# A change to a kernel

A Trainium2 kernel in Tile for eight cores. Each change is traced through the code before it is run; then its result is given, and at the end why.

## The reference

~~~python
import math
import jax, jax.numpy as jnp
from jax import lax
import numpy as np
D_MODEL = 1024
BATCH = 1
SEQ = 256
DEPTH = 1
POOL_WIDTH = D_MODEL // 2
POOL_WINDOWS = (2, 4, 8, 16)
N_POOL_GROUPS = 4
POOL_GROUP = POOL_WIDTH // N_POOL_GROUPS
HEAD_DIM = 64
N_Q_HEADS = (D_MODEL // 2) // HEAD_DIM
N_KV_HEADS = N_Q_HEADS // 4
Q_PER_KV = N_Q_HEADS // N_KV_HEADS
ATTN_WIDTH = N_Q_HEADS * HEAD_DIM
KV_WIDTH = N_KV_HEADS * HEAD_DIM
WINDOW = 128
BLOCK = 128
N_BUCKETS = 32
MAX_DISTANCE = 128
N_EXPERTS = 32
TOP_K = 4
D_FF = D_MODEL
SWIGLU_LIMIT = 7.0
SWIGLU_ALPHA = 1.702
RMS_EPS = 1e-5
IN_WIDTH = POOL_WIDTH + ATTN_WIDTH + 2 * KV_WIDTH + 2 * D_MODEL
SPLITS = (POOL_WIDTH,
          POOL_WIDTH + ATTN_WIDTH,
          POOL_WIDTH + ATTN_WIDTH + KV_WIDTH,
          POOL_WIDTH + ATTN_WIDTH + 2 * KV_WIDTH,
          POOL_WIDTH + ATTN_WIDTH + 2 * KV_WIDTH + D_MODEL)
kernel_name = "hybrid_pool_swa_sink_moe"
def rmsnorm(x, g):
    xf = x.astype(jnp.float32)
    y = xf * lax.rsqrt(jnp.mean(xf * xf, axis=-1, keepdims=True) + RMS_EPS)
    return (y * g.astype(jnp.float32)).astype(x.dtype)
def t5_bucket(dist):
    max_exact = N_BUCKETS // 2
    d = np.maximum(dist, 1).astype(np.float32)
    large = max_exact + (np.log(d / max_exact) / math.log(MAX_DISTANCE / max_exact)
                         * (N_BUCKETS - max_exact)).astype(np.int32)
    large = np.minimum(large, N_BUCKETS - 1)
    return np.where(dist < max_exact, dist, large).astype(np.int32)
def multiscale_pool(u, pool_w, pool_scale):
    B, S, _ = u.shape
    ug = u.reshape(B, S, N_POOL_GROUPS, POOL_GROUP).astype(jnp.float32)
    cs = jnp.cumsum(ug, axis=1)
    cs0 = jnp.pad(cs, ((0, 0), (1, 0), (0, 0), (0, 0)))
    pos = jnp.arange(1, S + 1, dtype=jnp.float32)
    means = []
    for g, w in enumerate(POOL_WINDOWS):
        lo = jnp.pad(cs0[:, :S + 1 - w, g], ((0, 0), (w - 1, 0), (0, 0)))
        cnt = jnp.minimum(pos, float(w))[None, :, None]
        means.append((cs[:, :, g] - lo) / cnt)
    z = (jnp.stack(means, axis=2) - ug).astype(u.dtype)
    z = jnp.einsum('bsgc,gcd->bsgd', z, pool_w)
    return z.reshape(B, S, POOL_WIDTH) * pool_scale
def sliding_window_attention(q, k, v, sinks, rel_bias):
    B, S, _ = q.shape
    nb = S // BLOCK
    qb = q.reshape(B, nb, BLOCK, N_KV_HEADS, Q_PER_KV, HEAD_DIM)
    k4 = k.reshape(B, S, N_KV_HEADS, HEAD_DIM)
    v4 = v.reshape(B, S, N_KV_HEADS, HEAD_DIM)
    pad = ((0, 0), (BLOCK, 0), (0, 0), (0, 0))
    kp, vp = jnp.pad(k4, pad), jnp.pad(v4, pad)
    blk = (B, nb, BLOCK, N_KV_HEADS, HEAD_DIM)
    kb = jnp.concatenate([kp[:, :S].reshape(blk), k4.reshape(blk)], axis=2)
    vb = jnp.concatenate([vp[:, :S].reshape(blk), v4.reshape(blk)], axis=2)
    qi = np.arange(BLOCK)[:, None]
    kj = np.arange(2 * BLOCK)[None, :]
    dist = BLOCK + qi - kj
    in_band = (dist >= 0) & (dist < WINDOW)
    bucket = t5_bucket(np.clip(dist, 0, None))
    bias = jnp.transpose(rel_bias[bucket].astype(jnp.float32), (2, 0, 1))
    bias = bias.reshape(N_KV_HEADS, Q_PER_KV, BLOCK, 2 * BLOCK)
    kpos = (np.arange(nb)[:, None, None] - 1) * BLOCK + kj[None]
    mask = in_band[None] & (kpos >= 0)
    scores = jnp.einsum('bnqhgd,bnkhd->bnhgqk', qb, kb,
                        preferred_element_type=jnp.float32) * (HEAD_DIM ** -0.5)
    scores = jnp.where(mask[None, :, None, None], scores + bias[None, None], -1e30)
    sink = jnp.broadcast_to(sinks.astype(jnp.float32).reshape(1, 1, N_KV_HEADS, Q_PER_KV, 1, 1),
                            scores.shape[:-1] + (1,))
    probs = jax.nn.softmax(jnp.concatenate([scores, sink], axis=-1), axis=-1)[..., :-1]
    out = jnp.einsum('bnhgqk,bnkhd->bnqhgd', probs.astype(v.dtype), vb)
    return out.reshape(B, S, ATTN_WIDTH)
def clamped_swiglu(hu):
    glu, lin = hu[..., ::2], hu[..., 1::2]
    glu = jnp.minimum(glu, SWIGLU_LIMIT)
    lin = jnp.clip(lin, -SWIGLU_LIMIT, SWIGLU_LIMIT)
    return glu * jax.nn.sigmoid(SWIGLU_ALPHA * glu) * (lin + 1.0)
def moe(h, w_router, b_router, w_up, b_up, w_down, b_down):
    B, S, D = h.shape
    t = h.reshape(-1, D)
    logits = (t @ w_router + b_router).astype(jnp.float32)
    top_vals, top_idx = lax.top_k(logits, TOP_K)
    top_w = jax.nn.softmax(top_vals, axis=-1)
    gates = jnp.einsum('tk,tke->te', top_w, jax.nn.one_hot(top_idx, N_EXPERTS, dtype=jnp.float32))
    out = jnp.zeros((t.shape[0], D), jnp.float32)
    for e in range(N_EXPERTS):
        act = clamped_swiglu(t @ w_up[e] + b_up[e])
        out = out + gates[:, e:e + 1] * (act @ w_down[e] + b_down[e]).astype(jnp.float32)
    return out.astype(h.dtype).reshape(B, S, D)
def setup_float32(seed: int = 0) -> dict:
    key = jax.random.key(0)
    ks = jax.random.split(key, 20)
    f32 = jnp.float32
    n = lambda k, shape, s: jax.random.normal(k, shape, f32) * s
    return {
        "x": n(ks[0], (BATCH, SEQ, D_MODEL), 1.0),
        "norm1_g": 1.0 + n(ks[1], (DEPTH, D_MODEL), 0.02),
        "w_in": n(ks[2], (DEPTH, D_MODEL, IN_WIDTH), D_MODEL ** -0.5),
        "pool_w": n(ks[3], (DEPTH, N_POOL_GROUPS, POOL_GROUP, POOL_GROUP), POOL_GROUP ** -0.5),
        "pool_scale": 1.0 + n(ks[4], (DEPTH, POOL_WIDTH), 0.02),
        "w_pool_proj": n(ks[5], (DEPTH, POOL_WIDTH, D_MODEL), POOL_WIDTH ** -0.5),
        "sinks": n(ks[6], (DEPTH, N_Q_HEADS), 1.0),
        "w_attn_proj": n(ks[7], (DEPTH, ATTN_WIDTH, D_MODEL), ATTN_WIDTH ** -0.5),
        "w_out": n(ks[8], (DEPTH, D_MODEL, D_MODEL), D_MODEL ** -0.5),
        "norm2_g": 1.0 + n(ks[9], (DEPTH, D_MODEL), 0.02),
        "w_router": n(ks[10], (DEPTH, D_MODEL, N_EXPERTS), D_MODEL ** -0.5),
        "b_router": n(ks[11], (DEPTH, N_EXPERTS), 0.01),
        "w_up": n(ks[12], (DEPTH, N_EXPERTS, D_MODEL, 2 * D_FF), D_MODEL ** -0.5),
        "b_up": n(ks[13], (DEPTH, N_EXPERTS, 2 * D_FF), 0.01),
        "w_down": n(ks[14], (DEPTH, N_EXPERTS, D_FF, D_MODEL), D_FF ** -0.5),
        "b_down": n(ks[15], (DEPTH, N_EXPERTS, D_MODEL), 0.01),
        "rel_bias": n(ks[16], (N_BUCKETS, N_Q_HEADS), 0.5),
        "final_g": 1.0 + n(ks[17], (D_MODEL,), 0.02),
    }
def reference_float32(x, norm1_g, w_in, pool_w, pool_scale, w_pool_proj, sinks, w_attn_proj, w_out,
              norm2_g, w_router, b_router, w_up, b_up, w_down, b_down, rel_bias, final_g):
    for l in range(DEPTH):
        h = rmsnorm(x, norm1_g[l])
        u, q, k, v, g_pool, g_attn = jnp.split(h @ w_in[l], SPLITS, axis=-1)
        y_pool = multiscale_pool(u, pool_w[l], pool_scale[l]) @ w_pool_proj[l]
        y_attn = sliding_window_attention(q, k, v, sinks[l], rel_bias) @ w_attn_proj[l]
        mixed = jax.nn.sigmoid(g_pool) * y_pool + jax.nn.sigmoid(g_attn) * y_attn
        x = x + mixed @ w_out[l]
        x = x + moe(rmsnorm(x, norm2_g[l]), w_router[l], b_router[l], w_up[l], b_up[l],
                    w_down[l], b_down[l])
    return rmsnorm(x, final_g)
_drawn_inputs = setup_float32
def setup_float32(seed=0):
    import zlib
    import numpy as np
    out = dict(_drawn_inputs(seed))
    spreads = {}
    factors = {'sinks': 2.829, 'b_up': 8.0, 'b_down': 8.0, 'final_g': 2.871}
    for name, (base, spread) in spreads.items():
        noise = np.random.default_rng([zlib.crc32(name.encode()), seed]).standard_normal(out[name].shape)
        drawn = base * np.exp(spread * noise) if base else spread * noise
        out[name] = __import__('jax').numpy.asarray(drawn.astype(out[name].dtype))
    for name, factor in factors.items():
        out[name] = (out[name] * factor).astype(out[name].dtype)
    return out
def setup_inputs():
    return {k: jnp.asarray(v).astype(jnp.bfloat16) for k, v in setup_float32(0).items()}
def reference(**inputs):
    out = reference_float32(**{k: v.astype(jnp.float32) for k, v in inputs.items()})
    return jax.tree.map(lambda v: v.astype(jnp.bfloat16), out)
~~~

## The kernel

This version passes the check below. Lines that stand in the diff are not repeated here, as marked.

~~~python
import math
import numpy as np
import ml_dtypes
from concourse import mybir, bass
G8 = [list(range(8))]
C = ("core_a", "core_b", "hbm")
AF = mybir.ActivationFunctionType
OP = mybir.AluOpType
BF = mybir.dt.bfloat16
F32 = mybir.dt.float32
AX = mybir.AxisListType
def input_shard_spec():
    return {
        "w_up": (None, C, None, None),
        "w_down": (None, C, None, None),
        "b_up": (None, C, None),
        "b_down": (None, C, None),
        "w_attn_proj": (None, None, C),
        "w_pool_proj": (None, None, C),
        "w_out": (None, C, None),
    }
def t5_bucket(dist):
    d = np.maximum(dist, 1).astype(np.float32)
    large = 16 + (np.log(d / 16) / math.log(128 / 16) * 16).astype(np.int32)
    large = np.minimum(large, 31)
    return np.where(dist < 16, dist, large).astype(np.int32)
def constants():
    onehot = np.zeros((33, 384), np.float32)
    for i in range(384):
        if 128 <= i <= 255:
            onehot[t5_bucket(np.array([255 - i]))[0], i] = 1.0
        else:
            onehot[32, i] = 1.0
    band = np.zeros((4, 256, 256), np.float32)
    for g, w in enumerate((2, 4, 8, 16)):
        for s in range(256):
            lo = max(0, s - w + 1)
# ... lines 38 to 50 stand in the diff
    sb = tc.alloc_tile_pool(name="sb", bufs=1)
    wpool = tc.alloc_tile_pool(name="wp", bufs=8)
    wk = tc.alloc_tile_pool(name="wk", bufs=2)
    ps = tc.alloc_tile_pool(name="ps", bufs=4, space=bass.MemoryType.PSUM)
    tags = ["bk", "acc"]
    def bank(shape, dt=F32):
# ... lines 57 to 76 stand in the diff
        t = st([128, 128], BF, name)
        nc.gpsimd.affine_select(t[:], ones[:], pattern, op, 0.0, base=base, channel_multiplier=mul)
        return t[:]
    mhalf = st([128, 1], F32, "mhalf")
    nc.gpsimd.memset(mhalf[:], -0.5)
# ... lines 82 to 89 stand in the diff
    nc.sync.dma_start(out=wA[:, :, 0:64], in_=wv[:, :, bass.ds(pid * 64 + 512, 64)])
    nc.sync.dma_start(out=wA[:, :, 64:128], in_=wv[:, :, bass.ds((pid // 4) * 64 + 1024, 64)])
    nc.sync.dma_start(out=wA[:, :, 128:192], in_=wv[:, :, bass.ds((pid // 4) * 64 + 1152, 64)])
    nc.sync.dma_start(out=wA[:, :, 192:256], in_=wv[:, :, bass.ds(pid * 64, 64)])
    rows = st([12, 128], BF, "rows")
    nc.scalar.dma_start(out=rows[0:8, :], in_=ins["norm1_g"][0].rearrange("(j p) -> j p", p=128))
    nc.scalar.dma_start(out=rows[8:12, :], in_=ins["pool_scale"][0].rearrange("(g d) -> g d", d=128))
# ... lines 97 to 103 stand in the diff
    wo = st([128, 1024], BF, "wo")
# ... lines 105 to 111 stand in the diff
    stream = []
    def piece(out_, in_):
        d = nc.sync.dma_start(out=out_, in_=in_)
        depth = 3 if len(stream) < 12 else 4
        if len(stream) >= depth:
            tc.add_manual_dep(d.ins, stream[-depth].ins.name, mybir.DependencyInfo(mybir.DependencyClass.Sync, mybir.DependencyReason.DATA), reason="throttle")
        stream.append(d)
# ... lines 119 to 125 stand in the diff
            nc.sync.dma_start(out=pw[:], in_=ins["pool_w"][0].rearrange("g (p k) d -> (g p) k d", k=4))
        if n == 4:
            nc.sync.dma_start(out=wpp[:], in_=ins["w_pool_proj"][0].rearrange("(g d) f -> d g f", d=128))
        if n == 5:
# ... lines 130 to 146 stand in the diff
                after(4 * h + k + 1)
            halves.append(t)
        wu.append(halves)
    def load_down(e):
        t = wpool.tile([128, 8, 1024], BF, name="w", tag="w")
        wdv = wd_d[e].rearrange("(j p) f -> p j f", p=128)
        for k in range(4):
            if e == 3 and k == 3:
                for q in range(2):
                    js = slice(4 * q, 4 * q + 4)
                    piece(t[:, js, 768:1024], wdv[:, js, 768:1024])
            elif e < 3:
                for q in range(2):
                    piece(t[:, 2 * k + q, :], wdv[:, 2 * k + q, :])
            else:
# ... lines 162 to 168 stand in the diff
    load_up(3)
# ... lines 170 to 176 stand in the diff
    iota1t = st([128, 2, 64], BF, "iota1")
    nc.gpsimd.iota(iota1t[:], [[0, 2], [1, 64]], base=1, channel_multiplier=0, allow_small_or_imprecise_dtypes=True)
    iota1 = iota1t[:].rearrange("p a b -> p (a b)")
    identf = st([128, 128], F32, "identf")
    nc.gpsimd.tensor_copy(identf[:], ident)
    quad = st([128, 4, 32], F32, "quad")
    nc.gpsimd.tensor_add(quad[:, 0, :], identf[:, 0:32], identf[:, 32:64])
    nc.gpsimd.tensor_add(quad[:, 1, :], identf[:, 64:96], identf[:, 96:128])
    nc.gpsimd.tensor_add(quad[:, 0, :], quad[:, 0, :], quad[:, 1, :])
    for c in range(1, 4):
        nc.gpsimd.tensor_copy(quad[:, c, :], quad[:, 0, :])
    sel = st([4, 4, 128], BF, "sel")
    nc.gpsimd.tensor_copy(sel[:], ident[0:4, 0:4].unsqueeze(2).to_broadcast([4, 4, 128]))
    sel2 = st([4, 4, 128], BF, "sel2")
# ... lines 191 to 206 stand in the diff
    ssq = st([128, 2], F32, "ssq")
    xn = st([128, 2, 1024], BF, "xn")
    rs1 = st([128, 2], F32, "rs1")
    hT = st([128, 8, 256], BF, "hT")
    cols = st([128, 12], BF, "cols")
    tp = bank([128, 12], BF)
    nc.tensor.transpose(tp[:], rows[:], ident[0:12, 0:12])
    nc.vector.tensor_copy(cols[:], tp[:])
    g1, psc = cols[:, 0:8], cols[:, 8:12]
    for b in range(2):
        nc.scalar.activation(xn[:, b, :], xs[:, b, :], AF.Square, accum_out=ssq[:, b : b + 1])
        nc.vector.tensor_scalar(rs1[:, b : b + 1], ssq[:, b : b + 1], 1.0 / 1024, 1e-5, OP.mult, OP.add)
        nc.gpsimd.tensor_tensor(rs1[:, b : b + 1], rs1[:, b : b + 1], mhalf[:], OP.pow)
        nc.vector.tensor_scalar(xn[:, b, :], xs[:, b, :], rs1[:, b : b + 1], None, OP.mult)
        tp = bank([128, 8, 128], BF)
        for j in range(8):
            nc.tensor.transpose(tp[:, j, :], xn[:, b, j * 128 : (j + 1) * 128], ident)
        nc.vector.tensor_tensor(hT[:, :, b * 128 : (b + 1) * 128], tp[:], g1.unsqueeze(2).to_broadcast([128, 8, 128]), OP.mult)
    qk = st([64, 2, 256], BF, "qk")
    qp = bank([64, 2, 256])
    for i in range(2):
        for j in range(8):
            nc.tensor.matmul(qp[:, i, :], wA[:, j, i * 64 : i * 64 + 64], hT[:, j, :], start=(j == 0), stop=(j == 7))
    nc.vector.tensor_scalar(qk[:, 0, :], qp[:, 0, :], 0.125, None, OP.mult)
    nc.scalar.copy(qk[:, 1, :], qp[:, 1, :])
    vu = st([128, 2, 128], BF, "vu")
    vp = bank([128, 2, 128])
    for b in range(2):
        for j in range(8):
# ... lines 236 to 242 stand in the diff
    nc.vector.tensor_reduce(nmx[:, 0:1], sp[:, 0:129], AX.X, OP.max, negate=True)
    nc.vector.tensor_reduce(nmx[:, 1:2], sp[:, 129:386], AX.X, OP.max, negate=True)
    pe = st([128, 386], BF, "pe")
    den = st([128, 2], F32, "den")
    nc.scalar.activation(pe[:, 0:129], sp[:, 0:129], AF.Exp, bias=nmx[:, 0:1], accum_out=den[:, 0:1])
    nc.scalar.activation(pe[:, 129:386], sp[:, 129:386], AF.Exp, bias=nmx[:, 1:2], accum_out=den[:, 1:2])
    rden = st([128, 2], F32, "rden")
    nc.vector.reciprocal(rden[:], den[:])
    pn = st([128, 3, 128], BF, "pn")
    nc.vector.tensor_scalar(pn[:, 0, :], pe[:, 0:128], rden[:, 0:1], None, OP.mult)
    nc.vector.tensor_scalar(pn[:, 1:3, :].rearrange("p a b -> p (a b)"), pe[:, 129:385], rden[:, 1:2], None, OP.mult)
    tp = bank([128, 3, 128], BF)
    for i in range(3):
        nc.tensor.transpose(tp[:, i, :], pn[:, i, :], ident)
# ... lines 257 to 264 stand in the diff
    azs = st([128, 256], BF, "azs")
    nc.vector.tensor_copy(azs[:], az[:])
    G1 = st([128, 8, 256], BF, "G1")
    def exchange(stream, dst, src, **kw):
        with tc.collective(replica_groups=G8, shared_outs=[dst], sems=1, stream=stream) as cc:
            (r,) = cc.sems
            inc = cc.remote_dma_broadcast_einops(dst, src, remote_sem=r, **kw)
            cc.wait_inc(r, inc, acquire=[dst])
    exchange("s0", G1[:], azs[:], repeat="R p f -> S p R f")
    th = st([128, 2, 256], F32, "th")
    gp = bank([128, 2, 256])
    for i in range(2):
        for j in range(8):
            nc.tensor.matmul(gp[:, i, :], wG[:, j, i * 128 : i * 128 + 128], hT[:, j, :], start=(j == 0), stop=(j == 7))
    nc.scalar.activation(th[:], gp[:], AF.Tanh, scale=0.5)
    tp = bank([128, 4, 128], BF)
    for k in range(4):
        nc.tensor.transpose(tp[:, k, :], pw[:, k, :], ident)
    pwT = st([128, 128, 4], BF, "pwT")
    for k in range(4):
        nc.vector.tensor_tensor(pwT[:, :, k].rearrange("d (g p) -> d g p", g=4), tp[:, k, :].rearrange("d (g p) -> d g p", g=4), psc.unsqueeze(2).to_broadcast([128, 4, 32]), OP.mult)
    M = st([128, 8, 128], BF, "M")
    for h in range(2):
        mp = bank([128, 4, 128])
        for k in range(4):
            c = 4 * h + k
            nc.tensor.matmul(mp[64:128, k, :], pwT[:, c * 16 : c * 16 + 16, :].rearrange("d p k -> d (p k)"), wpp[:, c // 2, :], start=True, stop=True)
        nc.scalar.copy(M[64:128, 4 * h : 4 * h + 4, :], mp[64:128])
    ya = bank([128, 256])
    yp = bank([128, 256])
    for c in range(8):
        nc.tensor.matmul(ya[:], wap[:, c, :], G1[0:64, c, :], start=(c == 0), stop=(c == 7))
        nc.tensor.matmul(yp[:], M[64:128, c, :], G1[64:128, c, :], start=(c == 0), stop=(c == 7))
    m1 = st([128, 256], F32, "m1")
    m2 = st([128, 256], F32, "m2")
    mx = st([128, 256], BF, "mx")
    nc.vector.scalar_tensor_tensor(m1[:], th[:, 0, :], 1.0, yp[:], OP.add, OP.mult)
# ... lines 302 to 309 stand in the diff
    bu = st([4, 2048], BF, "bu")
    bd = st([4, 1024], BF, "bd")
    nc.gpsimd.dma_start(out=bu[:], in_=ins["b_up"][0])
    nc.gpsimd.dma_start(out=bd[:], in_=ins["b_down"][0])
    wpart = st([128, 4, 2, 256], BF, "wpart")
    for a in range(2):
        for n in range(2):
            pb = bank([128, 512])
            nc.tensor.matmul(pb[:], mx[:, a * 128 : a * 128 + 128], wo[:, n * 512 : (n + 1) * 512], start=True, stop=True)
            if n == 0:
                nc.vector.tensor_scalar(wpart[:, 0:2, a, :], pb[:].rearrange("p (c f) -> p c f", c=2), 0.5, None, OP.mult)
            else:
                nc.scalar.mul(wpart[:, 2:4, a, :], pb[:].rearrange("p (c f) -> p c f", c=2), 0.5)
    RSP = "R (S q) c a f -> S (c a q) R f"
    def reduce_scatter(src, dst, extra, extra_ident):
        exchange("s1", dst[:], src[:], rearrange=RSP, sizes=dict(q=16))
        acc = bank([128, 256])
        nc.tensor.matmul(acc[:], extra_ident, extra, start=True, stop=False)
        for r in range(8):
            nc.tensor.matmul(acc[:], ident, dst[:, r, :], start=False, stop=(r == 7))
        return acc
    def norm_scale(acc, name):
        sq = st([128, 256], BF, name + "_sq")
        s = st([128, 1], F32, name + "_s")
        nc.scalar.activation(sq[:], acc, AF.Square, accum_out=s[:])
        tot = bank([128, 1])
        nc.tensor.matmul(tot[:], quad[:].rearrange("p c f -> p (c f)"), s[:], start=True, stop=True)
        r = st([128, 1], F32, name + "_r")
        nc.vector.tensor_scalar(r[:], tot[:], 1.0 / 1024, 1e-5, OP.mult, OP.add)
        nc.gpsimd.tensor_tensor(r[:], r[:], mhalf[:], OP.pow)
        return r
    R1 = st([128, 8, 256], BF, "R1")
    acc = reduce_scatter(wpart, R1, xo[:], ident)
    x2 = st([128, 256], F32, "x2")
    nc.vector.tensor_copy(x2[:], acc[:])
    r2 = norm_scale(acc[:], "n2")
    h2 = st([128, 256], F32, "h2")
    nc.vector.scalar_tensor_tensor(h2[:], x2[:], r2[:], gain2[:], OP.mult, OP.mult)
    h2b = st([128, 256], BF, "h2b")
    nc.vector.tensor_copy(h2b[:], h2[:])
    t2 = st([128, 4, 2, 256], BF, "t2")
    exchange("s2", t2[:], h2b[:], repeat="R (c a q) f -> S (R q) c a f", sizes=dict(a=2, c=4))
    wrf = st([128, 8, 32], F32, "wrf")
    nc.gpsimd.tensor_copy(wrf[:], wr[:])
    tpf = bank([128, 2, 128])
    for k in range(2):
        nc.tensor.transpose(tpf[:, k, :], h2[:, k * 128 : (k + 1) * 128], identf[:])
    h2T = st([128, 2, 128], F32, "h2T")
    nc.vector.tensor_copy(h2T[:], tpf[:])
    lp = bank([32, 32])
    for j in range(8):
        nc.tensor.matmul(lp[:], h2T[:, j % 2, (j // 2) * 32 : (j // 2) * 32 + 32], wrf[:, j, :], start=(j == 0), stop=(j == 7))
    lg = st([32, 32], F32, "lg")
    nc.vector.tensor_add(lg[:], lp[:], br[:])
    top = st([32, 8], F32, "top")
    nc.vector.max(top[:], lg[:])
    ntop = st([32, 1], F32, "ntop")
    nc.vector.tensor_scalar(ntop[:], top[:, 0:1], -1.0, None, OP.mult)
    ex = st([32, 32], F32, "ex")
    nc.scalar.activation(ex[:], lg[:], AF.Exp, bias=ntop[:])
    gs = st([32, 32], F32, "gs")
    gsum = st([32, 1], F32, "gsum")
    nc.vector.scalar_tensor_tensor(gs[:], lg[:], top[:, 3:4], ex[:], OP.is_ge, OP.mult, accum_out=gsum[:])
    grc = st([32, 1], F32, "grc")
    nc.vector.reciprocal(grc[:], gsum[:])
    gsb = st([32, 32], F32, "gsb")
    nc.vector.tensor_scalar(gsb[:], gs[:], grc[:], 0.5, OP.mult, OP.mult)
    gt = st([128, 2, 4], F32, "gt")
    exchange("s3", gt[:], gsb[:], rearrange="R (a q) (S e) -> S (R q) a e", sizes=dict(a=2, e=4))
    m = st([128, 2, 4], BF, "m")
    nc.vector.tensor_scalar(m[:], gt[:], 0.0, None, OP.is_gt)
    pp = bank([128, 2, 4])
    for a in range(2):
        nc.tensor.matmul(pp[:, a, :], (strict if a == 0 else incl), m[:, 0, :], start=True, stop=False)
        nc.tensor.matmul(pp[:, a, :], strict, m[:, 1, :], start=False, stop=True)
    pos = st([128, 2, 4], F32, "pos")
    nc.vector.scalar_tensor_tensor(pos[:], pp[:], 1.0, m[:], OP.add, OP.mult)
    cb = bank([1, 4])
    for a in range(2):
        nc.tensor.matmul(cb[:], ones[:, 0:1], m[:, a, :], start=(a == 0), stop=(a == 1))
    most = st([1, 1], mybir.dt.int32, "most")
    nc.vector.tensor_reduce(most[:], cb[:], AX.X, OP.max)
    P = st([128, 4, 2, 64], BF, "P")
    PG = st([128, 4, 2, 128], BF, "PG")
    S = st([128, 4, 2, 128], BF, "S")
    for e in range(4):
        for a in range(2):
            nc.vector.tensor_scalar(P[:, e, a, :], iota1[:, 0:64], pos[:, a, e : e + 1], None, OP.is_equal)
    for e in range(4):
# ... lines 399 to 405 stand in the diff
        gb = bank([128, 8, 64])
        for j in range(8):
            for a in range(2):
                nc.tensor.matmul(gb[:, j, :], t2[:, j // 2, a, j % 2 * 128 : j % 2 * 128 + 128], onehot[:, a, :], start=(a == 0), stop=(a == 1))
# ... lines 410 to 416 stand in the diff
        bks = [bank([128, 512]) for _ in range(2)]
        def mm(j, k):
            for h in range(2):
                cs = slice((2 * k + h) * 512, (2 * k + h + 1) * 512)
                o = bks[k][64 * h : 64 * h + 64, :]
                if j < 0:
                    nc.tensor.matmul(o, sel[:, e, 0:64], bu[:, cs], start=True, stop=False, skip_group_check=True)
                else:
                    nc.tensor.matmul(o, xg[:, j, :], w[j // 4][:, j % 4, cs], start=False, stop=(j == 7), skip_group_check=True)
        for j in range(-1, 8):
            if load and j in (0, 4):
                load(j)
            for k in range(2):
                mm(j, k)
        for k in range(2):
            b_ = bks[k]
            nc.vector.tensor_scalar(g[:, k, :], b_[:, 0::2], 7.0, None, OP.min)
            nc.scalar.activation(t[:, k, :], g[:, k, :], AF.Tanh, scale=0.851)
            nc.vector.tensor_scalar(l[:, k, :], b_[:, 1::2], 7.0, -7.0, OP.min, OP.max)
            nc.vector.scalar_tensor_tensor(l[:, k, :], l[:, k, :], 1.0, g[:, k, :], OP.add, OP.mult)
# ... lines 437 to 443 stand in the diff
                nc.tensor.transpose(tps[:, 2 * k + i, :], act[:, k, i * 128 : (i + 1) * 128], ident)
        nc.scalar.copy(actT[:].rearrange("p (k h i) s -> p k i h s", k=2, h=2), tps[:].rearrange("p (k i) (h s) -> p k i h s", k=2, h=2))
        return actT
    def down(e, act, w, dst, qs):
        b_ = bank([128, 4, 128])
        def mm(lhsT, r, **kw):
            for h in range(2):
                nc.tensor.matmul(b_[64 * h : 64 * h + 64, qs, :], lhsT, r.rearrange("p (q h i) -> p q h i", q=4, h=2)[:, qs, h, :], skip_group_check=True, **kw)
        mm(sel2[:, e, 0:64], bd[:, :], start=True, stop=False)
        for j in range(8):
            mm(act[:, j, :], w[:, j, :], start=False, stop=(j == 7))
# ... lines 455 to 462 stand in the diff
        for a in range(2):
            nc.tensor.transpose(tb[:, a, :], src[:, a, :], ident)
        nc.scalar.copy(dst, tb[:])
    acts = [up(0, gather(P[:, 0]), wu[0])]
    acts.append(up(1, gather(P[:, 1]), wu[1]))
    for e in range(4):
        spread(S[:, e], PG[:, e])
    down(0, flip(acts[0]), wd[0], Y[:, 0], ALL)
    scatter(S[:, 0], Y[:, 0], ALL, start=True)
    ow = wpool.tile([128, 4, 2048], BF, name="w", tag="w")
    owd = ow[:].rearrange("p a f -> p (a f)").rearrange("p (j f) -> p j f", j=8)
    count = nc.values_load(most[0:1, 0:1], min_val=0, max_val=256)
    with tc.If(count > 64, preferred_fallthrough_block=False):
        for e in range(4):
            pr = wk.tile([128, 2], F32, name="pr")
            nc.vector.tensor_copy(pr[:], pos[:, :, e])
            def reload(j):
                nc.gpsimd.dma_start(out=ow[:], in_=wu_d[e].rearrange("(j p) f -> p j f", p=128)[:, j : j + 4, :])
            with tc.For_i(0, 3):
                nc.vector.tensor_scalar(pr[:], pr[:], -64.0, None, OP.add)
                P2 = wk.tile([128, 2, 64], BF, name="P2")
                PG2 = wk.tile([128, 2, 128], BF, name="PG2")
                for a in range(2):
                    nc.vector.tensor_scalar(P2[:, a, :], iota1[:, 0:64], pr[:, a : a + 1], None, OP.is_equal)
                    nc.vector.tensor_scalar(PG2[:, a, :], iota1, pr[:, a : a + 1], gt[:, a, e : e + 1], OP.is_equal, OP.mult)
                S2 = wk.tile([128, 2, 128], BF, name="S2")
# ... lines 489 to 495 stand in the diff
        acts.append(up(e, gather(P[:, e]), wu[e]))
        if e == 2:
            down(1, flip(acts[1]), wd[1], Y[:, 1], ALL)
            scatter(S[:, 1], Y[:, 1], ALL)
    a2 = flip(acts[2])
    a3 = flip(acts[3])
    one = st([128, 1], F32, "one")
    nc.gpsimd.memset(one[:], 1.0)
    eps = st([128, 1], F32, "eps")
    nc.gpsimd.memset(eps[:], 1e-5)
# ... lines 506 to 551 stand in the diff
~~~

## The check

Each version is built for the chip and then run in the instruction-level simulator with its race detector on. The run must end, and the outputs must be finite and agree with the reference within bounds. A version can fail by a data race, a semaphore race, a deadlock, NaN or inf, wrong values, a read of memory that it has not written, or a refusal by the build. The simulator fills memory that was never written with NaN and refuses most reads of bytes that still belong to an earlier tile. Tile gives a tile its slot at its first write; tiles of one tag take their slots in the order in which the code first writes them, while other ready work may be reordered; a deadlock over slots is found when the kernel is built.

## Change 1, to the kernel above

~~~diff
--- before.py
+++ after.py
@@ -38,13 +38,14 @@
             band[g, lo : s + 1, s] = 1.0 / min(s + 1, w)
             band[g, s, s] -= 1.0
     b = ml_dtypes.bfloat16
+    band = np.concatenate([band[:, 0:128, 0:144], band[:, 128:256, 128:256]], 2)
     return onehot.astype(b), band.astype(b)
 def kernel(tc, ins, outs):
     nc = tc.nc
     onehot_np, band_np = constants()
     c_onehot = nc.inline_tensor(onehot_np, name="c_onehot")
     c_band = nc.inline_tensor(band_np, name="c_band")
-    skew = nc.dram_tensor("skew_rows", [128, 384], BF)
+    skew = nc.dram_tensor("skew_row", [1, 384], BF)
     x = ins["x"][0]
     w_in = ins["w_in"][0]
     out = outs[0][0]
@@ -57,20 +58,22 @@
         t = tags[0]
         tags.append(tags.pop(0))
         return ps.tile(shape, dt, name="bk", tag=t)
-    share = {"xs": "b0", "part0": "b0", "wpart": "b0", "xn": "b1", "R1": "b1", "full": "b1", "hT": "b7", "bu": "b7", "wap": "b8", "bd": "b8", "G1": "b2", "R20": "b2", "fin": "b2", "wA": "b4", "Y": "b4", "wG": "b5", "t2": "b5", "th": "b6", "S": "b6", "wo": "b9", "R21": "b9", "part1": "b10", "M": "b10", "m1": "c1", "m2": "c2", "qk": "c3", "h2": "c3", "pwT": "c4", "P": "c4", "pw": "c5", "h2T": "c5", "wpp": "c6", "wrf": "c6", "vrow": "c7", "pn": "c7", "pT": "c8", "oh": "c8", "gt_": "c9", "PG": "c9"}
+    share = {"xs": "b0", "part0": "b0", "wpart": "b0", "xn": "b1", "R1": "b1", "full0": "b1", "hT": "b7", "bu": "b7", "wap": "b8", "bd": "b8", "G1": "b2", "R20": "b2", "wA": "b4", "Y": "b4", "wG": "b5", "t2": "b5", "fin": "b5", "th": "b6", "S": "b6", "wo": "b9", "R21": "b9", "part1": "b10", "M": "b10", "m1": "c1", "m2": "c2", "qk": "c3", "h2": "c3", "pwT": "c4", "P": "c4", "pw": "c5", "h2T": "c5", "wpp": "c6", "wrf": "c6", "BB": "c7", "PG": "c9", "gain2": "c11", "full1": "c1", "full2": "c2", "part2": "c3", "R22": "c8", "oh": "c8"}
     def st(shape, dt, name):
         return sb.tile(shape, dt, name=name, tag=share.get(name, name))
     pid = nc.sync.partition_id()
     warm = st([128, 1], F32, "warm")
     nc.gpsimd.memset(warm[:], 0.0)
     nc.scalar.activation(warm[:], warm[:], AF.Exp)
+    SEG = [(0, 0, 128), (512, 2, 64), (768, 3, 64)]
     xs = st([128, 2, 1024], BF, "xs")
     for b in range(2):
         nc.sync.dma_start(out=xs[:, b, :], in_=x[b * 128 : (b + 1) * 128, :])
     wu_d = ins["w_up"][0]
     wd_d = ins["w_down"][0]
     first = wpool.tile([128, 4, 2048], BF, name="w", tag="w")
-    nc.sync.dma_start(out=first[:, 0, 0:1024], in_=wu_d[0][0:128, 0:1024])
+    for q in range(2):
+        nc.sync.dma_start(out=first[:, 0, q * 1024 : q * 1024 + 1024], in_=wu_d[0][0:128, q * 1024 : q * 1024 + 1024])
     ones = st([128, 128], BF, "ones")
     nc.gpsimd.memset(ones[:], 1.0)
     def mask(name, pattern, op, base, mul):
@@ -82,8 +85,9 @@
     ident = mask("ident", [[-1, 128]], OP.is_equal, 0, 1)
     oh = st([33, 384], BF, "oh")
     nc.scalar.dma_start(out=oh[:], in_=c_onehot[:, :])
-    rb = st([32, 1], BF, "rb")
-    nc.sync.dma_start(out=rb[:], in_=ins["rel_bias"][:, bass.ds(pid, 1)])
+    rbw = st([33, 1], BF, "rbw")
+    nc.gpsimd.memset(rbw[32:33, :], -1e30)
+    nc.sync.dma_start(out=rbw[0:32, :], in_=ins["rel_bias"][:, bass.ds(pid, 1)])
     wA = st([128, 8, 256], BF, "wA")
     wG = st([128, 8, 256], BF, "wG")
     wv = w_in.rearrange("(j p) f -> p j f", p=128)
@@ -97,7 +101,7 @@
     BB = st([128, 386], BF, "BB")
     sk1 = st([128, 1], BF, "sk1")
     nc.sync.dma_start(out=sk1[:], in_=ins["sinks"][0, bass.ds(pid, 1)].partition_broadcast(128))
-    band = st([128, 2, 256], BF, "band")
+    band = st([128, 272], BF, "band")
     pw = st([128, 4, 128], BF, "pw")
     wpp = st([128, 4, 128], BF, "wpp")
     wap = st([64, 8, 128], BF, "wap")
@@ -105,7 +109,7 @@
     xo = st([128, 256], BF, "xo")
     xo_view = x.rearrange("(a s q) f -> s a q f", a=2, s=8)
     grow = st([4, 256], BF, "grow")
-    frow = st([4, 2, 128], BF, "frow")
+    frow = st([4, 256], BF, "frow")
     wr = st([128, 8, 32], BF, "wr")
     br = st([32, 32], BF, "br")
     wu, wd = [], []
@@ -119,7 +123,7 @@
     def extra(n):
         if n == 1:
             nc.sync.dma_start(out=wG[:, :, 0:128], in_=wv[:, :, bass.ds(pid * 128 + 1280, 128)])
-            nc.sync.dma_start(out=band[:], in_=c_band[bass.ds(pid // 2, 1)].rearrange("o (b p) s -> p (o b) s", p=128))
+            nc.sync.dma_start(out=band[:], in_=c_band[bass.ds(pid // 2, 1)].rearrange("o p s -> p (o s)"))
         if n == 2:
             nc.sync.dma_start(out=wG[:, :, 128:256], in_=wv[:, :, bass.ds(pid * 128 + 2304, 128)])
         if n == 3:
@@ -130,17 +134,17 @@
             nc.sync.dma_start(out=wap[:], in_=ins["w_attn_proj"][0].rearrange("(c r) f -> r c f", r=64))
         if n == 6:
             nc.sync.dma_start(out=wo[:], in_=ins["w_out"][0])
-            for c in range(4):
-                nc.sync.dma_start(out=xo[c * 32 : c * 32 + 32, :], in_=xo_view[bass.ds(pid, 1), :, :, c * 256 : c * 256 + 256].rearrange("s a q f -> (s a) q f"))
-        if n == 7:
             nc.sync.dma_start(out=wr[:], in_=ins["w_router"][0].rearrange("(j p) e -> p j e", p=128))
+        if 7 <= n < 11:
+            c = n - 7
+            nc.sync.dma_start(out=xo[c * 32 : c * 32 + 32, :], in_=xo_view[bass.ds(pid, 1), :, :, c * 256 : c * 256 + 256].rearrange("s a q f -> (s a) q f"))
     def load_up(e, after=lambda n: None):
         halves = []
         for h in range(2):
             t = first if e == 0 and h == 0 else wpool.tile([128, 4, 2048], BF, name="w", tag="w")
             for k in range(4):
                 for q in range(2):
-                    if e == 0 and h == 0 and k == 0 and q == 0:
+                    if e == 0 and h == 0 and k == 0:
                         continue
                     qs = slice(q * 1024, (q + 1) * 1024)
                     piece(t[:, k, qs], wu_d[e].rearrange("(j p) f -> p j f", p=128)[:, 4 * h + k, qs])
@@ -162,7 +166,7 @@
                 piece(t[:, :, k * 256 : (k + 1) * 256], wdv[:, :, k * 256 : (k + 1) * 256])
         wd.append(t)
     load_up(0, extra)
-    load_up(1)
+    load_up(1, lambda n: extra(n + 8))
     load_down(0)
     load_up(2)
     load_down(1)
@@ -170,7 +174,8 @@
     load_down(2)
     load_down(3)
     nc.gpsimd.dma_start(out=grow[:], in_=ins["norm2_g"][0].rearrange("(c f) -> c f", c=4))
-    nc.gpsimd.dma_start(out=frow[:], in_=ins["final_g"].rearrange("(h c f) -> c h f", h=2, c=4))
+    for lo, c0, f in SEG:
+        nc.gpsimd.dma_start(out=frow[:, lo // 4 : lo // 4 + f], in_=ins["final_g"][c0 * 256 : c0 * 256 + 4 * f].rearrange("(c f) -> c f", c=4))
     nc.gpsimd.dma_start(out=br[:], in_=ins["b_router"][0].partition_broadcast(32))
     strict = mask("strict", [[1, 128]], OP.is_gt, 0, -1)
     incl = mask("incl", [[1, 128]], OP.is_ge, 0, -1)
@@ -191,16 +196,14 @@
     nc.gpsimd.tensor_scalar(sel2[:], sel[:], 2.0, None, OP.mult)
     blk = st([4, 4, 32], BF, "blk")
     nc.gpsimd.tensor_copy(blk[:], sel[:, :, 0:32])
-    rbw = st([33, 128], BF, "rbw")
-    nc.gpsimd.memset(rbw[32:33, :], -1e30)
-    nc.vector.tensor_copy(rbw[0:32, :], rb[:].to_broadcast([32, 128]))
-    bp = bank([128, 384])
+    flipm = mask("flipm", [[1, 128]], OP.is_equal, -127, 1)
+    bp = bank([1, 384])
     nc.tensor.matmul(bp[:], rbw[:], oh[:], start=True, stop=True)
-    vrow = st([128, 384], BF, "vrow")
+    vrow = st([1, 384], BF, "vrow")
     nc.vector.tensor_copy(vrow[:], bp[:])
     nc.scalar.dma_start(out=skew[:, :], in_=vrow[:])
-    sk = skew[:, :].flatten()[127 : 127 + 128 * 383].rearrange("(p w) -> p w", w=383)
-    nc.scalar.dma_start(out=BB[:, 129:385], in_=sk[:, 0:256])
+    sk = skew[0, :]
+    nc.scalar.dma_start(out=BB[:, 129:385], in_=bass.AP(sk.tensor, sk.offset, [[1, 128], [1, 256]]))
     nc.gpsimd.tensor_copy(BB[:, 128:129], sk1[:])
     nc.gpsimd.tensor_copy(BB[:, 385:386], sk1[:])
     nc.gpsimd.tensor_copy(BB[:, 0:128], BB[:, 257:385])
@@ -236,7 +239,7 @@
             nc.tensor.matmul(vp[:, b, :], hT[:, j, b * 128 : (b + 1) * 128], wA[:, j, 128:256], start=(j == 0), stop=(j == 7))
     nc.scalar.copy(vu[:], vp[:])
     sp = bank([128, 386])
-    nc.tensor.matmul(sp[:], ident, BB[:], start=True, stop=False, skip_group_check=True)
+    nc.tensor.matmul(sp[:], flipm, BB[:], start=True, stop=False, skip_group_check=True)
     nc.tensor.matmul(sp[:, 0:128], qk[:, 0, 0:128], qk[:, 1, 0:128], start=False, stop=True, skip_group_check=True)
     nc.tensor.matmul(sp[:, 129:385], qk[:, 0, 128:256], qk[:, 1, :], start=False, stop=True, skip_group_check=True)
     nmx = st([128, 2], F32, "nmx")
@@ -257,8 +260,9 @@
     pT = st([128, 3, 128], BF, "pT")
     nc.vector.tensor_copy(pT[:], tp[:])
     az = bank([128, 256])
-    for b in range(2):
-        nc.tensor.matmul(az[64:128, :], vu[:, b, 64:128], band[:, b, :], start=(b == 0), stop=(b == 1), skip_group_check=True)
+    nc.tensor.matmul(az[64:128, 0:128], vu[:, 0, 64:128], band[:, 0:128], start=True, stop=True, skip_group_check=True)
+    nc.tensor.matmul(az[64:128, 128:256], vu[:, 1, 64:128], band[:, 144:272], start=True, stop=False, skip_group_check=True)
+    nc.tensor.matmul(az[64:128, 128:144], vu[:, 0, 64:128], band[:, 128:144], start=False, stop=True, skip_group_check=True)
     nc.tensor.matmul(az[0:64, 0:128], vu[:, 0, 0:64], pT[:, 0, :], start=True, stop=True, skip_group_check=True)
     nc.tensor.matmul(az[0:64, 128:256], vu[:, 0, 0:64], pT[:, 1, :], start=True, stop=False, skip_group_check=True)
     nc.tensor.matmul(az[0:64, 128:256], vu[:, 1, 0:64], pT[:, 2, :], start=False, stop=True, skip_group_check=True)
@@ -302,8 +306,8 @@
     nc.vector.scalar_tensor_tensor(m2[:], th[:, 1, :], 1.0, ya[:], OP.add, OP.mult)
     nc.vector.tensor_add(mx[:], m1[:], m2[:])
     gain2 = st([128, 256], F32, "gain2")
-    gainf = st([128, 2, 128], F32, "gainf")
-    for dst, row in ((gain2[:], grow[:]), (gainf[:].rearrange("p h f -> p (h f)"), frow[:].rearrange("c h f -> c (h f)"))):
+    gainf = st([128, 256], F32, "gainf")
+    for dst, row in ((gain2[:], grow[:]), (gainf[:], frow[:])):
         gb_ = bank([128, 256])
         nc.tensor.matmul(gb_[:], blk[:].rearrange("p a b -> p (a b)"), row, start=True, stop=True)
         nc.scalar.copy(dst, gb_[:])
@@ -399,7 +403,7 @@
         for a in range(2):
             nc.vector.tensor_scalar(PG[:, e, a, :], iota1, pos[:, a, e : e + 1], gt[:, a, e : e + 1], OP.is_equal, OP.mult)
     tags[:] = ["bk"]
-    acc4 = [[ps.tile([128, 4, 128], F32, name="acc", tag="acc") for _ in range(2)] for _ in range(2)]
+    acc4 = [[ps.tile([128, 2, 2, 128], F32, name="acc", tag="acc") for _ in range(2)] for _ in range(2)]
     ALL = slice(0, 4)
     def gather(onehot):
         xg = wk.tile([128, 8, 64], BF, name="xg")
@@ -410,7 +414,7 @@
         nc.scalar.copy(xg[:], gb[:])
         return xg
     def up(e, xg, w, tag="act", load=None):
-        act = wk.tile([128, 2, 256], BF, name="act", tag=tag)
+        act = wk.tile([128, 2, 256], BF, name="act", tag=tag, bufs=1 if load else 2)
         g = wk.tile([128, 2, 256], BF, name="g")
         t = wk.tile([128, 2, 256], BF, name="t")
         l = wk.tile([128, 2, 256], BF, name="l")
@@ -437,7 +441,7 @@
             nc.vector.scalar_tensor_tensor(act[:, k, :], t[:, k, :], 1.0, l[:, k, :], OP.add, OP.mult)
         return act
     def flip(act, tag="actT"):
-        actT = wk.tile([128, 8, 64], BF, name="actT", tag=tag)
+        actT = wk.tile([128, 8, 64], BF, name="actT", tag=tag, bufs=2 if tag == "actT" else 1)
         tps = bank([128, 4, 128], BF)
         for k in range(2):
             for i in range(2):
@@ -455,8 +459,11 @@
         nc.scalar.copy(dst[:, qs, :], b_[:, qs, :])
     def scatter(s_, y, qs, start=False):
         for a in range(2):
-            for h in range(2):
-                nc.tensor.matmul(acc4[a][h][:, qs, :], s_[64 * h : 64 * h + 64, a, :], y[64 * h : 64 * h + 64, qs, :], start=start, stop=True, skip_group_check=True)
+            for qp in range(2):
+                lo, hi = max(qs.start, 2 * qp), min(qs.stop, 2 * qp + 2)
+                if lo < hi:
+                    for h in range(2):
+                        nc.tensor.matmul(acc4[h][qp][:, a, lo - 2 * qp : hi - 2 * qp, :], s_[64 * h : 64 * h + 64, a, :], y[64 * h : 64 * h + 64, lo:hi, :], start=start and a == 0, stop=True, skip_group_check=True)
     Y = st([128, 4, 4, 128], BF, "Y")
     def spread(dst, src):
         tb = bank([128, 2, 128], BF)
@@ -489,7 +496,7 @@
                 spread(S2[:], PG2)
                 a_ = flip(up(e, gather(P2), [ow, ow], "act2", reload), "actT2")
                 nc.gpsimd.dma_start(out=owd, in_=wd_d[e].rearrange("(j p) f -> p j f", p=128))
-                Y2 = wk.tile([128, 4, 128], BF, name="Y2")
+                Y2 = wk.tile([128, 4, 128], BF, name="Y2", bufs=1)
                 down(e, a_, owd, Y2, ALL)
                 scatter(S2, Y2, ALL)
     for e in (2, 3):
@@ -506,46 +513,71 @@
     nc.scalar.activation(warm[:], a3[:, 0, 0:1], AF.Sqrt, scale=0.0, bias=one[:])
     down(2, a2, wd[2], Y[:, 2], ALL)
     scatter(S[:, 2], Y[:, 2], ALL)
-    parts = [st([128, 4, 2, 128], BF, "part%d" % hf) for hf in range(2)]
-    R2 = [st([128, 8, 128], BF, "R2%d" % hf) for hf in range(2)]
-    rows_ = [st([128, 130], mybir.dt.int16, "rows%d" % hf) for hf in range(2)]
-    full = st([128, 2, 4, 2, 130], mybir.dt.int16, "full")
+    F = [f for _, _, f in SEG]
+    parts = [st([128, 4, 2, f], BF, "part%d" % i) for i, f in enumerate(F)]
+    R2 = [st([128, 8, f], BF, "R2%d" % i) for i, f in enumerate(F)]
+    mine = [st([128, f + 2], mybir.dt.int16, "mine%d" % i) for i, f in enumerate(F)]
+    full = [st([128, 4 + (i == 2), 2, f + 2], mybir.dt.int16, "full%d" % i) for i, f in enumerate(F)]
     sq = st([128, 128], BF, "sq")
-    def collect(hf):
-        exchange("s4" if hf == 0 else "s6", R2[hf][:], parts[hf][:], rearrange=RSP, sizes=dict(q=16))
-        b_ = bank([128, 128])
+    def collect(i):
+        lo, c0, f = SEG[i]
+        exchange("r%d" % i, R2[i][:], parts[i][:], rearrange=RSP, sizes=dict(q=16))
+        b_ = bank([128, f])
         for c in range(4):
-            cc_ = slice((2 * hf + c // 2) * 32, (2 * hf + c // 2) * 32 + 32)
-            nc.tensor.matmul(b_[c * 32 : c * 32 + 32, :], identf[cc_, cc_], x2[cc_, c % 2 * 128 : c % 2 * 128 + 128], start=True, stop=False, skip_group_check=True, tile_position=(cc_.start, c * 32))
+            cb_ = c0 + c * f // 256
+            rows_ = slice(cb_ * 32, cb_ * 32 + 32)
+            nc.tensor.matmul(b_[c * 32 : c * 32 + 32, :], identf[rows_, rows_], x2[rows_, c * f % 256 : c * f % 256 + f], start=True, stop=False, skip_group_check=True, tile_position=(rows_.start, c * 32))
         for r in range(8):
-            nc.tensor.matmul(b_[:], ident, R2[hf][:, r, :], start=False, stop=(r == 7), skip_group_check=True)
-        nc.scalar.activation(sq[:], b_[:], AF.Square, accum_out=rows_[hf][:, 128:130].bitcast(F32))
-        nc.vector.tensor_mul(rows_[hf][:, 0:128].bitcast(BF), b_[:], gainf[:, hf, :])
-        exchange("s5" if hf == 0 else "s7", full[:, hf], rows_[hf][:], repeat="R (c a q) f -> S (R q) c a f", sizes=dict(a=2, c=4))
+            nc.tensor.matmul(b_[:], ident, R2[i][:, r, :], start=False, stop=(r == 7), skip_group_check=True)
+        nc.scalar.activation(sq[:, 0:f], b_[:], AF.Square, accum_out=mine[i][:, f : f + 2].bitcast(F32))
+        nc.vector.tensor_mul(mine[i][:, 0:f].bitcast(BF), b_[:], gainf[:, lo // 4 : lo // 4 + f])
+        exchange("g%d" % i, full[i][:, 0:4], mine[i][:], repeat="R (c a q) f -> S (R q) c a f", sizes=dict(a=2, c=4))
+    def squares(i):
+        return full[i][:, :, :, F[i] : F[i] + 2].bitcast(F32).rearrange("p c a o -> p a (c o)")
     for q in range(4):
         down(3, a3, wd[3], Y[:, 3], slice(q, q + 1))
         scatter(S[:, 3], Y[:, 3], slice(q, q + 1))
-        for a in range(2):
-            for h in range(2):
-                (nc.scalar.copy if h else nc.vector.tensor_copy)(parts[q // 2][:, q % 2 * 2 + h, a, :], acc4[a][h][:, q, :])
-        if q % 2 == 1:
-            collect(q // 2)
-    ssum = st([128, 2], F32, "ssum")
+        for h in range(2):
+            src = acc4[h][q // 2][:, :, q % 2, :]
+            if q < 2:
+                dst = parts[0][:, 2 * q + h, :, :]
+            else:
+                dst = parts[q - 1][:, 2 * h : 2 * h + 2, :, :].rearrange("p c a f -> p a c f")
+                src = src.rearrange("p a (c f) -> p a c f", c=2)
+            (nc.scalar.copy if h else nc.vector.tensor_copy)(dst, src)
+        if q > 0:
+            collect(q - 1)
+    ssum = st([128, 2, 2], F32, "ssum")
     rf = st([128, 2], F32, "rf")
-    nc.vector.tensor_reduce(ssum[:], full[:, :, :, :, 128:130].bitcast(F32).rearrange("p h c a o -> p a h (c o)"), AX.XY, OP.add)
-    nc.scalar.activation(rf[:], ssum[:], AF.Sqrt, scale=1.0 / 1024, bias=eps[:])
+    for i in range(2):
+        nc.vector.tensor_reduce(ssum[:, i, :], squares(i), AX.X, OP.add)
+    nc.vector.tensor_add(full[2][:, 4, :, 64:66].bitcast(F32).rearrange("p a o -> p (a o)"), ssum[:, 0, :], ssum[:, 1, :])
+    nc.vector.tensor_reduce(ssum[:, 0, :], squares(2), AX.X, OP.add)
+    nc.scalar.activation(rf[:], ssum[:, 0, :], AF.Sqrt, scale=1.0 / 1024, bias=eps[:])
     nc.vector.reciprocal(rf[:], rf[:])
     fin = st([128, 2, 1024], BF, "fin")
     ov = out.rearrange("(a p) d -> p a d", a=2)
+    def finish(a, i, cl, eng):
+        lo, _, f = SEG[i]
+        src = full[i][:, cl, a, 0:f].bitcast(BF)
+        dst = fin[:, a, lo + cl.start * f : lo + cl.stop * f].rearrange("p (c f) -> p c f", f=f)
+        if eng == "act":
+            nc.scalar.mul(dst, src, rf[:, a : a + 1])
+        else:
+            nc.vector.tensor_scalar(dst, src, rf[:, a : a + 1], None, OP.mult)
+    def store(a, lo, hi):
+        nc.sync.dma_start(out=ov[:, a, lo:hi], in_=fin[:, a, lo:hi])
+    half = [slice(0, 2), slice(2, 4)]
     for a in range(2):
-        for hf in range(2):
-            cs = slice(hf * 512, hf * 512 + 512)
-            src = full[:, hf, :, a, 0:128].bitcast(BF)
-            dst = fin[:, a, cs].rearrange("p (c f) -> p c f", c=4)
-            if (a, hf) == (1, 1):
-                nc.scalar.mul(dst, src, rf[:, a : a + 1])
-            else:
-                nc.vector.tensor_scalar(dst, src, rf[:, a : a + 1], None, OP.mult)
-            nc.sync.dma_start(out=ov[:, a, cs], in_=fin[:, a, cs])
+        if a == 0:
+            for k in range(2):
+                finish(a, 0, half[k], "dve")
+                store(a, 256 * k, 256 * k + 256)
+        else:
+            finish(a, 0, ALL, "dve")
+            store(a, 0, 512)
+        finish(a, 1, ALL, "act" if a == 0 else "dve")
+        finish(a, 2, ALL, "act" if a == 1 else "dve")
+        store(a, 512, 1024)
     for p_ in (ps, wk, wpool, sb):
         p_.release()
~~~

### Trace

1. Hunks in order.
 - `band` is cut and joined to [4,128,272]. `skew` becomes [1,384].
 - The `share` map is redrawn: `fin` to b5, `full0` b1, `full1` c1, `full2` c2, `part2` c3, `R22` c8, with `pn`, `pT` and `vrow` on their own tags.
 - `SEG` is added. `first` gets two DMAs. `rbw` is [33,1] with a memset and a DMA.
 - The `band` and `frow` tiles change shape, and `extra` spreads the `xo` loads over n=7..10.
 - `flipm` replaces `ident` in `sp`; `BB` loads through a hand-built access pattern.
 - Pool matmuls into `az` become three.
 - `acc4` is indexed [h][qp]; `scatter` starts only at a==0. `act2`, `actT2` and `Y2` get bufs=1.
 - The tail has three segments, streams r0..r2 and g0..g2, a fifth slot in `full2`, and new stores.

2. Skew arithmetic. Formerly partition p read flat 127+383p+j, which is row p, entry 127-p+j. Now [[1,128],[1,256]] gives BB[p,129+j]=row[p+j]. The largest index is 127+255=382, below 384. `flipm` keeps a one where -127+p+i==0, so output row i takes p=127-i, giving row[127-i+j], the old value. Columns 128 and 385 hold the same sink on every partition, so the flip leaves them alone, and `BB[:, 0:128]` is copied from 257:385 as before. Zeros times -1e30 stay zero.

3. Is the bias row made correctly? `rbw[32:33]` is memset and `rbw[0:32]` is loaded, so all 33 rows of the stationary operand are written. Output is [1,384] fp32, 1536 bytes, one bank. `vrow` [1,384] goes to `skew[:, :]`. The read names `sk.tensor`, the same DRAM tensor, so the dependence is on the same bytes. The Trainium skill's DMA page says two DMAs on one queue are unordered without a completion wait; that wait rests on Tile seeing the overlap on this tensor, and both accesses name it. Overlapping source rows are a repeated source, which that page allows.

4. Band. For s≥128 and input below 128, the widest window 16 needs s-15≤127, so s≤142, inside 128:144. The tile holds [0:144] of block 0, then block 1 at 144:272. The matmuls use 0:128, 144:272 and 128:144, right for their vu blocks. Bits: the first start writes 0:128 and is complete; the second start clears the bank for quadrants 2 and 3 and sets 128:256; the third, with `start=False`, finds bits set at 128:144 and adds. The attention matmuls use quadrants 0 and 1, a separate zero region. Could the first start slip between the second and third? All three need only `vu` (one copy) and `band` (one DMA) as inputs, and as they write one bank of one tile, Tile keeps them on TensorE's queue in code order.

5. Loads. `load_up` calls `after(4*h+k+1)`, so extra runs 1..8 for expert 0, then 9..16 through the lambda. c = n-7 takes 0,1 at 7,8 and 2,3 at 9,10; 11 and up do nothing. All four 32-row bands of `xo` are written. `wr` moved to n==6. `first[:, 0, :]` gets both halves from rows 0:128, and the `continue` now skips both at k=0. Complete.

6. Accumulators. Each acc4[h][qp] is [128,2,2,128] fp32, 2048 bytes, so four banks. At expert 0 with ALL: a=0, qp=0 covers 0:2, qp=1 covers 2:4, with start clearing each bank. At a=1, start is False; bits for the a=1 half are clear, so it overwrites. No second start follows, so a=0 survives. Does a==1 risk adding stale data? Only if it ran before a==0; both write one bank of one tile, and there Tile keeps two TensorE instructions in code order. Row tiles h=0 and h=1 go to different banks, as the PSUM page demands. For q=3: qp=0 gives lo=3, hi=2, skipped; qp=1 gives 3:4, index 1.

7. Evacuation. Column of (q,h,i) is 256q+128h+i. q<2: part0 chunk 2q+h of 128. q=2: part1 chunks 2h, 2h+1 of 64; q=3: part2 likewise. Source and destination are both [128,2,2,64]. collect(0), (1), (2) run at q=1,2,3, after their parts are full. The q=0 copy and the q=1 scatter share a bank across engines; Tile serializes those.

8. Collect. i=0: c=3 gives cb=1, offset 128. i=1: cb=2, offsets 0,64,128,192. i=2: cb=3, same. Each start is in its own output quadrant, and the eight `ident` matmuls add over set bits. `bk` slots: collects may hold banks while exchanges fly, and downs rotate through the remaining ones; two held when the q=3 down comes leaves two. No cycle appears.

9. Tags. c1: m1 then full1 (1056 bytes). c2: m2 then full2 (5·2·66·2=1320). c3: qk, h2, part2. c8: oh then R22. b5: wG, t2, fin; t2's last reader is the expert-3 gather, ahead of fin. Each later tile's predecessor has its last reader earlier, and first writes follow code order. Remote writers must not arrive early; `shared_outs=[dst]` declares the slot as before. Space: +768 and +1024 from split tags, about +330 from c1/c2, against -3072 from the single buffers and -480 from band, so it shrinks. The act2, actT2 and Y2 tiles are each written and consumed once per loop trip, so one slot suffices.

10. Final norm. `mine` holds the square sum at int16 offset f, 128 or 64, hence 4-byte aligned; so are rows of 130 and 66. ssum[:,0] and [:,1] sum four chunks each; the add writes full2 slot 4 at 64:66 only, and `squares(2)` reads five slots at 64:66 only: 0..3 from the exchange, 4 local. No unwritten byte is read. Then sqrt and reciprocal.

11. Finish. Destination columns lo+c·f match SEG. a=0 stores 0:256, 256:512, 512:1024; a=1 stores 0:512, 512:1024. Each range is filled first. Gains: frow columns 0:128, 128:192, 192:256 come from 0, 512, 768, matching `gainf` slices. Six stream names replace four; no printed line limits them, and the Trainium skill does not say.

12. No fault was found. The riskiest new access is the a=1 matmul without start in a freshly cleared bank, closed by `start=start and a == 0` with a outermost; next is the hand-built skew read, bounded at 382. The forecast is a pass, with residual doubt over builder limits on streams and DRAM tracking.

Verdict before the run: it passes the check (chance of passing: 82 in 100).

### Result

The version passed the check.

## Why change 1 passed

A near version gave wrong values:

~~~text
AssertionError: relative error 1.520225e-01 > 2e-2
assert 0.15202246383667312 < 0.02
~~~

From that version to this one:

~~~diff
--- before.py
+++ after.py
@@ -464,5 +464,5 @@
                 if lo < hi:
                     for h in range(2):
-                        nc.tensor.matmul(acc4[h][qp][:, a, lo - 2 * qp : hi - 2 * qp, :], s_[64 * h : 64 * h + 64, a, :], y[64 * h : 64 * h + 64, lo:hi, :], start=start, stop=True, skip_group_check=True)
+                        nc.tensor.matmul(acc4[h][qp][:, a, lo - 2 * qp : hi - 2 * qp, :], s_[64 * h : 64 * h + 64, a, :], y[64 * h : 64 * h + 64, lo:hi, :], start=start and a == 0, stop=True, skip_group_check=True)
     Y = st([128, 4, 4, 128], BF, "Y")
     def spread(dst, src):
~~~

The change folds both token halves `a` of one output quarter pair into a single accumulator, `[128, 2, 2, 128]`: 512 fp32, or 2048 bytes, exactly one bank. Before it, `acc4[a][h]` gave each half its own bank, so a start for one half could not touch the other.

The PSUM page's rule decides the case: a matmul with `first_mm` clears the written-bits of the whole 2 KiB bank on the quadrants that it writes, and leaves the data. With plain `start=start`, expert 0's a=1 matmul clears the bits that the a=0 matmul has just set. The a=0 numbers remain, but the next `scatter` into a=0, issued without a start, finds clear bits and overwrites them. Expert 0's first contribution is lost for tokens 0 to 127, with no race and no NaN. That fits `relative error 1.520225e-01 > 2e-2`.

`start=start and a == 0` prevents it. The only start in each bank is the first matmul in code order. The a=1 half then meets clear bits and overwrites, and every later matmul finds set bits and adds. The a=0 and a=1 matmuls stay in code order, since both write one bank of one tile, where Tile gives two TensorE instructions queue order.

The trace in hindsight. The forecast was right. Step 6 decided it, and step 12 named the same matmul as the riskiest: the start at a=0 clears the bank, a=1 overwrites, and "No second start follows, so a=0 survives". The near version supplies exactly that second start.

Recounted: largest skew index 382, `full1` 1056 and `full2` 1320 bytes, 3072 bytes saved by single buffers.

The end of step 4 ("in code order"), the slot count in step 8 and the early-arrival remark in step 9 rested partly on inference about scheduling. The pass settles, for the build and the simulator, the doubts about six streams, the DRAM dependence of the skew read, slots and space; it is no run on the chip.

To carry over. When a relayout puts accumulations that stay open together, and that formerly had separate PSUM banks, into one bank, check that only the first matmul issued in each bank and quadrant carries the start, because any later start clears the written-bits of the neighbour's partial sum and the next accumulation overwrites it.
